# Two-layer trunk: gated convolution mixer, dilated attention and feed-forward blocks

A Trainium2 kernel in raw Bass, and a series of changes to it. Each change is traced through the code, then its result is given.

Weights stream as slabs of 1024 columns through a ring of four slots: the sync engine loads `w_stage`, the scalar engine writes the rounded half `w_hi`, Pool writes the remainder `w_lo`, and the tensor engine multiplies both halves and counts each finished slab in `w_used`. In the first layer the vector engine sums most of the 31-wide convolution taps into `acc`. For chunks 0 and 1 the scalar engine also writes tap products into two halves of `mixed`, and Pool adds these under `tap_product` and `tap_added`. The second layer runs attention in four rounds of two heads, with scores, softmax and values passing between the engines through eight PSUM banks. Every order between engines is an explicit semaphore, and many dependent steps inside the vector engine use the `link` counter.

## The inputs

The reference program's inputs, by name, type and shape:

~~~text
x: float32 [1, 512, 1024]
positions: int32 [1, 512]
ev_w_in: float32 [1, 1024, 2048]
ev_conv_w: float32 [1, 31, 512]
ev_conv_b: float32 [1, 512]
ev_conv_ln_g: float32 [1, 512]
ev_conv_ln_b: float32 [1, 512]
ev_sgu_ln_g: float32 [1, 512]
ev_sgu_ln_b: float32 [1, 512]
ev_w_spatial: float32 [1, 8, 128, 128]
ev_b_spatial: float32 [1, 8, 128]
ev_w_out: float32 [1, 1024, 1024]
od_w_qkv: float32 [1, 1024, 9216]
od_w_out: float32 [1, 1024, 1024]
ffn_w_gate: float32 [2, 1024, 2816]
ffn_w_up: float32 [2, 1024, 2816]
ffn_w_down: float32 [2, 2816, 1024]
ln_g: float32 [2, 2, 1024]
ln_b: float32 [2, 2, 1024]
~~~

## The kernel

This version passes the check below. Parts that the changes do not touch are left out, as marked.

~~~python
from contextlib import ExitStack
import numpy as np
import concourse.bass as bass
from concourse import mybir
F32 = mybir.dt.float32
F32R = mybir.dt.float32r
I32 = mybir.dt.int32
ACT = mybir.ActivationFunctionType
ALU = mybir.AluOpType
AXX = mybir.AxisListType.X
P = 128
D_MODEL = 1024
SEQ = 512
TILES = SEQ // P
KD = D_MODEL // P
CONV_CH = D_MODEL // 2
CONV_WIDTH = 31
PAD = CONV_WIDTH - 1
CC = CONV_CH // P
SGU_GROUPS = 8
GROUP_CH = CONV_CH // SGU_GROUPS
HEADS = 8
DH = 128
ROT = DH // 4
ROPE_THETA = 500000.0
NG = 3
DIL = 4
FFN = 2816
KF = FFN // P
ALPHA = 4.0 ** 0.25
EPS = 1e-5
SCALE = float(DH) ** -0.5
MASKED = -3.0e38
SLAB = 1024
RING = 4
N_IN, N_OUT, N_UP, N_DOWN, N_ATT = 16, 8, 2 * KF, KF, 72
S_IN = 0
# ... lines 38 to 40 left out
S_ATT = S_DOWN0 + N_DOWN
# ... lines 42 to 44 left out
N_SLABS = S_DOWN1 + N_DOWN
HEADS_ROUND = 2
ROUND_SLABS = 2 * (HEADS_ROUND * NG + NG)
ROUNDS_BODY = 2
TURNS = HEADS // (HEADS_ROUND * ROUNDS_BODY)
BLOCKS_A = 2 * TILES - 1
BLOCKS = BLOCKS_A + 2 * TILES
C_MASKA, C_MASKB, C_L, C_LT, C_R, C_UT, C_FREQ, C_SIGN = 0, 512, 1024, 1536, 2048, 2052, 2180, 2181
N_CONST = 2182
TWO_PI = 2.0 * np.pi
BIG = 2048.0
PI_A = (6.25, 17.0 / 512.0)
# ... lines 57 to 61 left out
ROUND_MAGIC = 1.5 * 2.0 ** 23
PI_SAFE = 3.1415925
def constant_table():
# ... lines 65 to 78 left out
    c[:, C_FREQ] = np.tile(freq, P // half)
    c[:, C_SIGN] = np.tile(np.concatenate([-np.ones(half), np.ones(half)]), P // ROT)
    return c
def trunk(nc, x, positions, ev_w_in, ev_conv_w, ev_conv_b, ev_conv_ln_g, ev_conv_ln_b, ev_sgu_ln_g,
# ... lines 83 to 85 left out
    with ctx:
        def sb(name, shape, dt=F32, scope=ctx):
            return scope.enter_context(nc.sbuf_tensor(name, shape, dt))
        def sem(name):
            return ctx.enter_context(nc.semaphore(name))
# ... lines 91 to 112 left out
        ps = [ctx.enter_context(nc.psum_tensor(f"ps{j}", [P, 512], F32)) for j in range(8)]
# ... lines 114 to 197 left out
        mean_done = sem("mean_done")
        xc_set = sem("xc_set")
        sq_set = sem("sq_set")
        var_done = sem("var_done")
        std_set = sem("std_set")
# ... lines 203 to 227 left out
        v_copied = sem("v_copied")
        far_turned = sem("far_turned")
        angles_set = sem("angles_set")
        tables_set = sem("tables_set")
        diff_set = sem("diff_set")
        diff_exp = sem("diff_exp")
        fac_set = sem("fac_set")
        fac_turned = sem("fac_turned")
        fac_copied = sem("fac_copied")
        probs_set = sem("probs_set")
        pt_done = sem("pt_done")
        pt_copied = sem("pt_copied")
        o_done = sem("o_done")
        near_copied = sem("near_copied")
        o_set = sem("o_set")
        othi_set = sem("othi_set")
        ot_set = sem("ot_set")
        block = ctx.enter_context(nc.Block())
        dve_taps = (12, 19)
        pool_taps = [(c, w) for c in range(2) for w in range(dve_taps[c], CONV_WIDTH)]
        chunk_taps = [CONV_WIDTH - n for n in dve_taps]
        def conv_taps(slab):
            start = 3 * (slab - 6)
            stop = start + 3 if slab < 15 else len(pool_taps)
            return [(n, *pool_taps[n]) for n in range(start, stop)] if 6 <= slab <= 15 else []
        class Link:
            def __init__(self, eng, which):
                self.eng, self.sem, self.n = eng, which, 0
            def mark(self, ins):
                ins.then_inc(self.sem, 1)
                self.n = self.n + 1
                return self.n
            def wait(self, value=None):
                self.eng.wait_ge(self.sem, self.n if value is None else value)
        def slab_view(slab):
            def chunks(w):
                return w.rearrange("(k p) n -> p k n", p=P)
            def cols(w, c):
                return chunks(w)[:, :, c * P:(c + 1) * P]
            def square(w, k, c0):
                return chunks(w)[:, k:k + 2, c0:c0 + 512]
            def rows(w, k):
                return chunks(w)[:, k:k + 1, :]
            if slab < S_OUT0:
                s = slab - S_IN
                if s < 8:
                    return cols(ev_w_in[0], CC * (s % 2) + s // 2)
                if s < 12:
                    return square(ev_w_in[0], 2 * (s - 8), 3 * CONV_CH)
                return cols(ev_w_in[0], 2 * CC + s - 12)
            if slab < S_UP0:
                s = slab - S_OUT0
                if s < 4:
                    return square(ev_w_out[0], CC + 2 * (s % 2), 512 * (s // 2))
                return rows(ev_w_out[0], s - 4)
            if S_DOWN0 <= slab < S_ATT:
                return rows(ffn_w_down[0], slab - S_DOWN0)
            if S_OUT1 <= slab < S_UP1:
                return rows(od_w_out[0], slab - S_OUT1)
            if slab >= S_DOWN1:
                return rows(ffn_w_down[1], slab - S_DOWN1)
            raise ValueError("this slab is addressed in its loop")
        @block.sync
        def _(sp):
            def load_view(slab, turns, view):
                slot = slab % RING
                if slab >= RING:
                    sp.wait_ge(w_lo_ready, slab - RING + 1 + RING * turns)
                dst = w_stage[slot][:, :].rearrange("p (k n) -> p k n", k=view.shape[1])
                sp.dma_start(dst, view).then_inc(w_loaded[slot], 16)
            def load(slab):
                load_view(slab, 0, slab_view(slab))
            def load_ln(e, layer, which):
                if e:
                    sp.wait_ge(x_normed, 4 * e)
                    sp.wait_ge(x_normed_end, 4 * e)
                for dst, src in ((norm_g, ln_g), (norm_b, ln_b)):
                    sp.dma_start(dst[:, :], src[layer, which:which + 1, :].partition_broadcast(P)
                                 ).then_inc(ln_loaded[e], 16)
# ... lines 307 to 329 left out
            def load_up(first, layer):
                gate_up = [w[layer].rearrange("(k p) (s n) -> p k s n", p=P, n=P) for w in (ffn_w_gate, ffn_w_up)]
                with sp.Fori(0, N_UP // RING) as t:
                    for j in range(RING):
                        load_view(first + j, t, gate_up[j % 2][:, :, 2 * t + j // 2, :])
            def load_down(first, layer, e):
                rows = ffn_w_down[layer].rearrange("(k p) n -> p k n", p=P)
                load(first)
                load(first + 1)
                load_ln(e, layer, 1)
                with sp.Fori(0, (N_DOWN - 2) // RING) as t:
                    for j in range(RING):
                        load_view(first + 2 + j, t, rows[:, bass.ds(RING * t + 2 + j, 1), :])
# ... lines 343 to 374 left out
        def _(pool):
            pool.memset(ones[:, :], 1.0 / CONV_CH).then_inc(ones_set, 1)
            pool.memset(eps[:, :], EPS).then_inc(ones_set, 1)
            pool.memset(a_pad[:, :, 0:PAD], 0.0).then_inc(pad_set, 1)
            def split_low(slab, turns=0):
                pool.wait_ge(w_hi_ready, slab + 1 + RING * turns)
                pool.tensor_tensor(w_lo[slab % RING][:, :], w_stage[slab % RING][:, :],
                                   w_hi[slab % RING][:, :].bitcast(F32), ALU.subtract).then_inc(w_lo_ready, 1)
            def add_shift(e, i):
                for half in range(2):
                    xh = x_res[:, i, half * 512:(half + 1) * 512]
                    pool.wait_ge(x_gained, 4 * e + 2 * i + half + 1)
                    pool.tensor_tensor(xh, xh, norm_b[:, half * 512:(half + 1) * 512], ALU.add).then_inc(x_normed, 1)
            def norm(e, following):
                if e < 3:
                    split_low(following)
                add_shift(e, 0)
                add_shift(e, 1)
                if e < 3:
                    for j in range(1, RING):
                        split_low(following + j)
            for slab in range(S_UP0):
                split_low(slab)
                for n, c, w in conv_taps(slab):
# ... lines 399 to 401 left out
                    if n:
                        pool.wait_ge(tap_added, n)
                    pool.tensor_tensor(acc[:, c, :], acc[:, c, :], mixed[:, n % 2, :], ALU.add).then_inc(tap_added, 1)
            norm(0, S_UP0)
            def feed_forward(up, down, e):
                with pool.Fori(1, N_UP // RING) as t:
                    for j in range(RING):
                        split_low(up + j, t)
                with pool.Fori(0, N_DOWN // RING) as t:
                    for j in range(RING):
                        split_low(down + j, t)
                for slab in range(down + N_DOWN // RING * RING, down + N_DOWN):
                    split_low(slab)
                norm(e, down + N_DOWN)
# ... lines 416 to 424 left out
        def _(pe):
            def slab_ready(slab, turns=0):
                pe.wait_ge(w_lo_ready, slab + 1 + RING * turns)
            def columns(slab, bank, tiles=(0, TILES)):
                hi, lo = (w[slab % RING][:, :].rearrange("p (k n) -> p k n", n=P) for w in (w_hi, w_lo))
                at = slice(tiles[0] * P, tiles[1] * P)
                for k in range(KD):
                    pe.matmul(ps[bank][:, at], hi[:, k, :], xt_hi[:, k, at], start=(k == 0), stop=False)
                    pe.matmul(ps[bank][:, at], hi[:, k, :], xt_lo[:, k, at], start=False, stop=False)
                    last = pe.matmul(ps[bank][:, at], lo[:, k, :], xt_hi[:, k, at], start=False, stop=(k == KD - 1))
                return last
            def columns_behind_norm(first, banks, e, turn=True, turns=0):
                pe.wait_ge(xt_set, 2 * TILES * (e + 1) + 4)
                for j, bank in enumerate(banks):
                    slab_ready(first + j, turns)
                    columns(first + j, bank, (0, 2))
                    if turn and j < 2:
                        turn_x(e + 1, 2 + j)
                pe.wait_ge(xt_set, 2 * TILES * (e + 2))
                for j, bank in enumerate(banks):
                    columns(first + j, bank, (2, TILES)).then_inc(w_used, 1)
            def tokens(slab, base, width, bank, t_hi, t_lo, tile, first, end):
                hi, lo = (w[slab % RING][:, base:base + width] for w in (w_hi, w_lo))
                o = ps[bank][:, 0:width]
                pe.matmul(o, t_hi[:, tile * P:(tile + 1) * P], hi, start=first, stop=False)
                pe.matmul(o, t_hi[:, tile * P:(tile + 1) * P], lo, start=False, stop=False)
                return pe.matmul(o, t_lo[:, tile * P:(tile + 1) * P], hi, start=False, stop=end)
# ... lines 452 to 515 left out
            for pair in range(CC):
                if pair == CC - 1:
                    pe.wait_ge(xc_set, CC)
                for n in range(TILES):
                    for h in (2 * pair, 2 * pair + 1):
# ... lines 521 to 525 left out
            def gating_rows(half):
                for s in range(2):
                    slab = S_OUT0 + 2 * half + s
                    slab_ready(slab)
                    if half == 0:
                        pe.wait_ge(mixlo_set, 2 * s + 2)
                        if s == 1:
                            for c in range(CC):
                                pe.wait_ge(sq_set, c + 1)
                                last = pe.matmul(ps[7][:, :], ones[:, :], acc[:, c, :], start=(c == 0),
                                                 stop=(c == CC - 1))
# ... lines 537 to 543 left out
            def both_halves(slab, t_hi, t_lo, row, i, first, end):
                for half in range(2):
                    last = tokens(slab, 512 * half, 512, i + 4 * half, t_hi[:, row, :], t_lo[:, row, :], i, first, end)
                return last
            def whole_rows(slab, t_hi, t_lo, row, first=False):
                slab_ready(slab)
                for i in range(TILES):
                    last = both_halves(slab, t_hi, t_lo, row, i, first, False)
                last.then_inc(w_used, 1)
# ... lines 553 to 556 left out
            def finish_tiles(e, slab, t_hi, t_lo, row):
                for j in range(3):
                    slab_ready(slab + j)
                for i in range(TILES):
                    for j in range(3):
                        last = both_halves(slab + j, t_hi, t_lo, row + j, i, False, j == 2)
                        if i == TILES - 1:
                            last.then_inc(w_used, 1)
                            if j == 1 and e < 3:
                                turn_x(e + 1, 0)
                    if i < TILES - 1:
# ... lines 568 to 575 left out
            def feed_forward(layer, up, down, e):
                done = layer * KF
                def product(slab, t, bank):
                    slab_ready(slab, t)
                    columns(slab, bank).then_inc(w_used, 1)
                columns_behind_norm(up, (0, 4, 1), e - 1)
                product(up + 3, 0, 5)
                with pe.Fori(1, N_UP // RING) as t:
                    for j in range(2):
                        pe.wait_ge(hid_set, done + 2 * t + j - 1)
                        product(up + 2 * j, t, j)
                        product(up + 2 * j + 1, t, 4 + j)
                for k in range(KF - 3):
                    pe.wait_ge(ht_set, done + k + 1)
                    if k == 0:
                        pe.wait_ge(hid_set, done + KF)
                    whole_rows(down + k, ht_hi, ht_lo, k, k == 0)
                pe.wait_ge(ht_set, done + KF)
                finish_tiles(e, down + KF - 3, ht_hi, ht_lo, KF - 3)
# ... lines 595 to 600 left out
            with pe.Fori(0, TURNS) as turn:
                for r in range(ROUNDS_BODY):
# ... lines 603 to 606 left out
                    def scores(s):
                        h, g = divmod(s, NG)
                        q, key = qk[:, s % 2, 0, :], qk[:, s % 2, 1, :]
                        pe.wait_ge(qk_set, rnd * n_qk + s + 1)
                        if h == 1 and g < 2:
                            pe.wait_ge(max_set, rnd * 2 * HEADS_ROUND + g + 1)
                        for i in range(TILES):
                            lhs = q[:, i * P:(i + 1) * P]
                            if g:
                                c = (i % 2) * 2 * P + (g - 1) * P
                                last = pe.matmul(ps[6 + i // 2][:, c:c + P], lhs, key[:, i * P:(i + 1) * P],
                                                 start=True, stop=True)
                            elif i == 0:
                                last = pe.matmul(ps[4][:, P:2 * P], lhs, key[:, 0:P], start=True, stop=True)
                            else:
                                c = (i % 2) * 2 * P
                                last = pe.matmul(ps[4 + i // 2][:, c:c + 2 * P], lhs,
                                                 key[:, (i - 1) * P:(i + 1) * P], start=True, stop=True)
                        last.then_inc(far_done if g else near_done, 1)
                    for s in range(n_qk):
                        if s >= 2:
                            pe.wait_ge(qk_copied, rnd * n_qk + s - 1)
                        if r == 0 and s == 0:
                            columns_behind_norm(first, (0, 1), 1, False, passed)
                        else:
                            for c in range(2):
                                slab = first + 2 * s + c
                                slab_ready(slab, passed)
                                columns(slab, 2 * (s % 2) + c).then_inc(w_used, 1)
                        if s:
                            scores(s - 1)
                    for g in range(NG):
                        for a in range(2):
                            slab = first + 2 * n_qk + 2 * g + a
                            slab_ready(slab, passed)
                            for i in range(TILES):
                                if a == 0 and g == 0 and i % 2 == 0:
                                    pe.wait_ge(qk_copied, rnd * n_qk + n_qk - 1 + i // 2)
                                elif a == 0 and g:
                                    pe.wait_ge(v_copied, (rnd * NG + g - 1) * TILES + i + 1)
                                cols = slice(i * P, (i + 1) * P) if g == 0 else slice(i, SEQ, DIL)
                                o = ps[i][:, 0:HEADS_ROUND * DH]
                                for k in range(4):
                                    hi, lo = (w[slab % RING][:, k * 256:(k + 1) * 256] for w in (w_hi, w_lo))
                                    t_hi, t_lo = (t[:, 4 * a + k, cols] for t in (xt_hi, xt_lo))
                                    pe.matmul(o, t_hi, hi, start=(a == 0 and k == 0), stop=False)
                                    pe.matmul(o, t_hi, lo, start=False, stop=False)
                                    last = pe.matmul(o, t_lo, hi, start=False, stop=(a == 1 and k == 3))
                                if a == 1 and i < TILES - 1:
                                    last.then_inc(v_done, 1)
                            last.then_inc(w_used, 1)
                            if g == 0 and a == 0:
                                scores(n_qk - 1)
                        if g == 1:
# ... lines 661 to 672 left out
                    def turn_probs(h):
                        for q in range(4):
                            if h == 0:
                                pe.wait_ge(probs_set, rnd * HEADS_ROUND + 1)
                            else:
                                pe.wait_ge(probs_set, rnd * HEADS_ROUND + 2)
                                pe.wait_ge(pt_copied, (rnd * HEADS_ROUND + h - 1) * 4 + q + 1)
                            for b in range(4 * q, min(4 * q + 4, BLOCKS)):
                                last = pe.transpose(ps[4 + q][:, (b % 4) * P:(b % 4 + 1) * P],
                                                    probs[:, h, b * P:(b + 1) * P], ident[:, :])
                            last.then_inc(pt_done, 1)
                    def values(h):
# ... lines 685 to 689 left out
                        for j in range(TILES):
                            w = min(2, TILES - j) * P
                            if j % 2 == 0:
                                pe.wait_ge(pt_copied, n + j // 2 + 1)
# ... lines 694 to 696 left out
                        for j in range(TILES):
                            b = BLOCKS_A + 2 * j
                            pe.wait_ge(pt_copied, n + (b + 1) // 4 + 1)
                            for g in range(2):
                                last = pe.matmul(far[:, j * P:(j + 1) * P], v_att[:, 1 + g, j, hd],
                                                 probs_t[:, (b + g) * P:(b + g + 1) * P],
                                                 start=(j == 0 and g == 0), stop=(g == 1), skip_group_check=True)
                        last.then_inc(o_done, 1)
                    turn_probs(0)
                    values(0)
                    turn_probs(1)
                    values(1)
                    pe.wait_ge(o_set, (rnd + 1) * HEADS_ROUND)
            pe.wait_ge(ot_set, HEADS)
            for k in range(HEADS - 3):
# ... lines 712 to 715 left out
        def _(act):
            def split_high(slab, turns=0):
                act.wait_ge(w_loaded[slab % RING], 16 * (slab // RING + 1) + 16 * turns)
                if slab >= RING:
                    act.wait_ge(w_used, slab - RING + 1 + RING * turns)
                act.activation(w_hi[slab % RING][:, :], w_stage[slab % RING][:, :], ACT.Copy).then_inc(w_hi_ready, 1)
            def x_high(e, i):
                for half in range(2):
                    act.wait_ge(xt_turned, 2 * TILES * e + 2 * i + half + 1)
                    act.activation(xt_hi[:, 4 * half:4 * half + 4, i * P:(i + 1) * P],
                                   ps[i + 4 * half][:, :].rearrange("p (c n) -> p c n", n=P), ACT.Copy
                                   ).then_inc(xt_hi_set, 1)
            def norm(e, following):
                if e < 3:
                    split_high(following)
                for i in range(TILES):
                    n = e * TILES + i
                    act.wait_ge(row_summed, n + 1)
                    act.activation(xt_lo[:, :, i * P:(i + 1) * P], x_res[:, i, :].rearrange("p (c n) -> p c n", n=P),
                                   ACT.Square, bias=neg_mean[:, i:i + 1], accum_out=sq_sum[:, i:i + 1]
                                   ).then_inc(ln_sq, 1)
                    act.wait_ge(ln_sq, n + 1)
                    act.activation(std[:, i:i + 1], sq_sum[:, i:i + 1], ACT.Sqrt, bias=eps[:, 0:1],
                                   scale=1.0 / D_MODEL).then_inc(ln_std, 1)
                    if i and e < 3:
                        if i >= 2:
                            split_high(following + i - 1)
                        x_high(e + 1, i - 1)
                    act.wait_ge(ln_scale, n + 1)
                    act.activation(x_res[:, i, :], x_res[:, i, :], ACT.Identity, bias=shift[:, i:i + 1],
                                   scale=rstd[:, i:i + 1]).then_inc(x_scaled, 1)
                if e < 3:
                    split_high(following + 3)
                    x_high(e + 1, TILES - 1)
            act.wait_ge(ones_set, 2)
            for i in range(TILES):
                x_high(0, i)
                if i == 1:
                    split_high(0)
            for slab in range(1, RING):
                split_high(slab)
            for n, table in enumerate((sin_t, cos_t)):
                act.wait_ge(angles_set, n + 1)
                for q in range(TILES):
                    last = act.activation(table[:, q * P:(q + 1) * P], rot_tmp[ROT * q:ROT * (q + 1), 3 - n, :], ACT.Sin)
                last.then_inc(tables_set, 1)
            def multiply_taps(slab):
                for n, c, w in conv_taps(slab):
                    if w == dve_taps[c]:
                        act.wait_ge(a_set, c + 1)
                    if n >= 2:
                        act.wait_ge(tap_added, n - 1)
                    at = c * CONV_WIDTH + w
                    act.activation(mixed[:, n % 2, :], a_pad[:, c, w:w + SEQ], ACT.Copy, scale=par[:, at:at + 1]
                                   ).then_inc(tap_product, 1)
            def split_and_taps(slab):
                split_high(slab)
                multiply_taps(slab)
            for c in range(CC):
                act.wait_ge(w_used, S_IN + 2 * c + 2)
                if c >= 2:
                    act.wait_ge(a_set, c - 1)
                act.activation(sig[:, c % 2, :], ps[2 * (c % 2) + 1][:, :], ACT.Sigmoid).then_inc(sig_set, 1)
                if c == 0:
                    act.wait_ge(par_turned, 1)
                    act.activation(par[:, :], ps[4][:, 0:CC * CONV_WIDTH + 12], ACT.Copy).then_inc(par_set, 1)
                    act.wait_ge(par_set, 1)
                split_and_taps(2 * c + 4)
                split_and_taps(2 * c + 5)
            for slab in range(12, 15):
                split_and_taps(slab)
            for i in range(TILES):
                if i < TILES - 1:
                    act.wait_ge(v_in, i + 1)
                else:
                    act.wait_ge(w_used, S_IN + 12)
                act.activation(v_tok[:, i, :], ps[4 + i][:, :], ACT.Gelu).then_inc(v_gelu, 1)
            act.wait_ge(v_var, TILES)
            act.activation(std[:, 0:TILES], mean_var[:, :, 1], ACT.Sqrt, bias=eps[:, 0:1]).then_inc(v_std, 1)
            split_and_taps(15)
            for c in range(CC):
                act.wait_ge(w_used, S_IN + 12 + c + 1)
                act.activation(u_t[:, c, :], ps[c][:, :], ACT.Gelu).then_inc(u_set, 1)
                split_high(16 + c)
            for c in range(CC):
                act.wait_ge(xc_set, c + 1)
                act.activation(acc[:, c, :], a_pad[:, c, 0:SEQ], ACT.Square).then_inc(sq_set, 1)
            for c in range(CC):
                act.wait_ge(g_set, c + 1)
                act.activation(mix_hi[:, CC + c, :], mixed[:, c % 2, :], ACT.Copy).then_inc(mixhi_set, 1)
            split_high(20)
            act.wait_ge(var_done, 1)
            act.activation(sig[:, 0, :], ps[7][:, :], ACT.Sqrt, bias=eps[:, 0:1]).then_inc(std_set, 1)
            gain, offset = CC * CONV_WIDTH + 4, CC * CONV_WIDTH + 8
            for c in range(CC):
                act.wait_ge(y_set, c + 1)
                if c >= 2:
                    act.wait_ge(mixlo_set, CC + c - 1)
                act.activation(mixed[:, c % 2, :], a_pad[:, c, 0:SEQ], ACT.Silu, scale=par[:, gain + c:gain + c + 1],
                               bias=par[:, offset + c:offset + c + 1]).then_inc(silu_set, 1)
                act.wait_ge(silu_set, c + 1)
                act.activation(mix_hi[:, c, :], mixed[:, c % 2, :], ACT.Copy).then_inc(mixhi_set, 1)
                if c < 3:
                    split_high(21 + c)
            norm(0, S_UP0)
            def feed_forward(layer, up, down, e):
                done = layer * KF
                def chunk(t, j):
                    n = done + 2 * t + j
                    act.wait_ge(w_used, up + 4 * t + 2 * j + 1)
                    if not (layer == 0 and isinstance(t, int) and t + j == 0):
                        act.wait_ge(ht_set, n)
                    act.activation(hidden[:, 0, :], ps[j][:, :], ACT.Silu).then_inc(gate_set, 1)
                    split_high(up + 4 + 2 * j, t)
                    act.wait_ge(hid_set, n + 1)
                    act.activation(ht_hi[:, bass.ds(2 * t + j, 1), :], hidden[:, :, :], ACT.Copy).then_inc(hthi_set, 1)
                    split_high(up + 5 + 2 * j, t)
                for j in range(2):
                    chunk(0, j)
                with act.Fori(1, N_UP // RING) as t:
                    for j in range(2):
                        chunk(t, j)
                with act.Fori(0, (N_DOWN - RING) // RING) as t:
                    for j in range(RING):
                        split_high(down + RING + j, t)
                for slab in range(down + N_DOWN // RING * RING, down + N_DOWN):
                    split_high(slab)
                norm(e, down + N_DOWN)
            feed_forward(0, S_UP0, S_DOWN0, 1)
            with act.Fori(0, TURNS) as turn:
                for r in range(ROUNDS_BODY):
# ... lines 847 to 850 left out
                    def copy_qk(s):
                        g = s % NG
                        act.wait_ge(w_used, first + 2 * s + 2 + RING * passed)
                        for c in range(2):
                            src = ps[2 * (s % 2) + c][:, :]
                            dst = qk[:, s % 2, c, :]
                            if g:
                                src = src.rearrange("p (m r) -> p r m", r=DIL)
                                dst = dst.rearrange("p (r m) -> p r m", r=DIL)
                            if s >= 2 and c == 0:
                                act.wait_ge(*((far_done, rnd * 2 * HEADS_ROUND + 2 * ((s - 2) // NG) + (s - 2) % NG)
                                              if (s - 2) % NG else
                                              (near_done, rnd * HEADS_ROUND + (s - 2) // NG + 1)))
                            last = act.activation(dst, src, ACT.Copy)
                        last.then_inc(qk_copied, 1)
                    def exps(h, far):
                        n = rnd * 2 * HEADS_ROUND + 2 * h + far
                        act.wait_ge(max_set, n + 1)
                        st = st_far if far else st_near
                        for i in range(TILES):
                            if far:
                                p = probs[:, h, (BLOCKS_A + 2 * i) * P:(BLOCKS_A + 2 * i + 2) * P]
                            else:
                                p = probs[:, h, max(0, 2 * i - 1) * P:(2 * i + 1) * P]
                            last = act.activation(p, p, ACT.Exp, bias=st[:, 0, h, i:i + 1], scale=SCALE,
                                                  accum_out=st[:, 1, h, i:i + 1])
                        last.then_inc(exp_set, 1)
                    for s in range(n_qk):
                        copy_qk(s)
                        split_high(first + 2 * s + 4, passed)
                        split_high(first + 2 * s + 5, passed)
                        if s in (1, 4):
                            exps(s // NG, 0)
# ... lines 884 to 886 left out
                    for g in range(NG):
                        slab = first + 2 * n_qk + 2 * g
                        if g:
                            split_high(slab + 4, passed)
                        for i in range(TILES):
                            if i < TILES - 1:
                                act.wait_ge(v_done, (rnd * NG + g) * (TILES - 1) + i + 1)
                            else:
                                act.wait_ge(w_used, slab + 2 + RING * passed)
                            act.activation(v_att[:, g, i, :], ps[i][:, 0:HEADS_ROUND * DH], ACT.Copy
# ... lines 897 to 903 left out
                    for h in range(HEADS_ROUND):
# ... lines 905 to 914 left out
                        act.activation(o_near[:, :], ps[2 * h][:, :], ACT.Copy).then_inc(near_copied, 1)
                        act.wait_ge(o_set, rnd * HEADS_ROUND + h + 1)
                        act.activation(ot_hi[:, bass.ds(rnd * HEADS_ROUND + h, 1), :],
                                       o_sum[:, :].rearrange("p (a n) -> p a n", a=1), ACT.Copy).then_inc(othi_set, 1)
# ... lines 919 to 923 left out
        def _(dve):
# ... lines 925 to 945 left out
            def norm_scale(e, i):
                dve.wait_ge(ln_std, e * TILES + i + 1)
                link.mark(dve.reciprocal(rstd[:, i:i + 1], std[:, i:i + 1]))
                link.wait()
                dve.tensor_tensor(shift[:, i:i + 1], neg_mean[:, i:i + 1], rstd[:, i:i + 1], ALU.mult
                                  ).then_inc(ln_scale, 1)
# ... lines 952 to 964 left out
            def norm(e):
                for i in range(TILES):
                    norm_in(e, i)
                    if i:
                        norm_gain(e, i - 1)
                    norm_scale(e, i)
                    if i and e < 3:
                        x_low(e + 1, i - 1)
                norm_gain(e, TILES - 1)
                if e < 3:
                    x_low(e + 1, TILES - 1)
# ... lines 976 to 980 left out
            def turns_of(src, scale, phase):
                link.mark(dve.tensor_scalar(k, src, scale, phase, ALU.mult, ALU.add))
                link.wait()
                link.mark(dve.tensor_scalar(k, k, ROUND_MAGIC, None, ALU.add))
                link.wait()
                link.mark(dve.tensor_scalar(k, k, -ROUND_MAGIC, None, ALU.add))
                link.wait()
            def take(dst, src, part):
                link.mark(dve.scalar_tensor_tensor(out=dst, in0=k, scalar=-part, in1=src, op0=ALU.mult, op1=ALU.add))
                link.wait()
# ... lines 991 to 1004 left out
            for n, phase in enumerate((0.0, 0.25)):
# ... lines 1006 to 1009 left out
                take(r, r, PI_B3)
                link.mark(dve.tensor_scalar(r, r, phase * TWO_PI, PI_SAFE, ALU.add, ALU.min))
                link.wait()
                dve.tensor_scalar(r, r, -PI_SAFE, None, ALU.max).then_inc(angles_set, 1)
            dve.wait_ge(tables_set, 2)
            link.mark(dve.tensor_scalar(sin_t[:, :], sin_t[:, :], cst[0:ROT, C_SIGN:C_SIGN + 1], None, ALU.mult))
            def gate_in(c):
                dve.wait_ge(sig_set, c + 1)
                dve.tensor_tensor(a_pad[:, c, PAD:PAD + SEQ], ps[2 * (c % 2)][:, :], sig[:, c % 2, :], ALU.mult
                                  ).then_inc(a_set, 1)
            self_tap = {}
            def taps(*steps):
                for c, w in steps:
                    src = a_pad[:, c, w:w + SEQ]
                    weight = par[:, c * CONV_WIDTH + w:c * CONV_WIDTH + w + 1]
                    bias = par[:, CC * CONV_WIDTH + c:CC * CONV_WIDTH + c + 1]
                    if w == 0:
                        ins = dve.tensor_scalar(acc[:, c, :], src, weight, bias, ALU.mult, ALU.add)
                    else:
                        link.wait(self_tap[c])
                        ins = dve.scalar_tensor_tensor(out=acc[:, c, :], in0=src, scalar=weight, in1=acc[:, c, :],
                                                       op0=ALU.mult, op1=ALU.add)
                    if c < 2 and w == dve_taps[c] - 1:
                        ins.then_inc(sum_begun, 1)
                    elif w == CONV_WIDTH - 1:
                        ins.then_inc(acc_set, 1)
                    else:
                        self_tap[c] = link.mark(ins)
            gate_in(0)
            dve.wait_ge(wsp_loaded, 16)
            for half in range(2):
                dve.wait_ge(wsp_turned, half + 1)
                dve.tensor_tensor(wsp_t[:, 4 * half:4 * half + 4, :],
                                  ps[5 + half][:, :].rearrange("p (h n) -> p h n", n=P),
                                  cst[:, C_UT:C_UT + P].unsqueeze(1).broadcast_to([P, 4, P]), ALU.mult).then_inc(wsp_set, 1)
            dve.wait_ge(a_set, 1)
            dve.wait_ge(par_set, 1)
            taps(*((0, w) for w in range(dve_taps[0])))
            gate_in(1)
            dve.wait_ge(a_set, 2)
            taps(*((1, w) for w in range(dve_taps[1] - 8)))
            gate_in(2)
            dve.wait_ge(a_set, 3)
            ahead = 8
            taps(*(step for w in range(ahead) for step in ((1, dve_taps[1] - 8 + w), (2, w))))
            gate_in(3)
            dve.wait_ge(a_set, 4)
            rest = [(2, w) for w in range(ahead, CONV_WIDTH)] + [(3, w) for w in range(CONV_WIDTH)]
            rest.sort(key=lambda step: step[1] - (ahead if step[0] == 2 else 0))
            before, between = 38, 3
            taps(*rest[:before])
            rest = rest[before:]
            def some_taps():
                taps(*rest[:between])
                del rest[:between]
            dve.wait_ge(sgu_loaded, 16 * (2 + SGU_GROUPS))
            for i in range(TILES):
                dve.wait_ge(v_gelu, i + 1)
                link.mark(dve.bn_stats(stats[:, 6 * (i % 2):6 * (i % 2) + 6], v_tok[:, i, :]))
                link.wait()
                dve.bn_aggr(mean_var[:, i, :], stats[:, 6 * (i % 2):6 * (i % 2) + 6]).then_inc(v_var, 1)
            for i in range(TILES):
                if i == 0:
                    dve.wait_ge(v_var, TILES)
                link.mark(dve.scalar_tensor_tensor(out=v_tok[:, i, :], in0=v_tok[:, i, :], scalar=mean_var[:, i, 0:1],
                                                   in1=sgu_g[:, :], op0=ALU.subtract, op1=ALU.mult))
            dve.wait_ge(v_std, 1)
            link.mark(dve.reciprocal(rstd[:, 0:TILES], std[:, 0:TILES]))
            link.wait()
            for i in range(TILES):
                dve.scalar_tensor_tensor(out=v_tok[:, i, :], in0=v_tok[:, i, :], scalar=rstd[:, i:i + 1],
                                         in1=sgu_b[:, :], op0=ALU.mult, op1=ALU.add).then_inc(v_set, 1)
            taps(*rest)
            dve.wait_ge(mean_done, 1)
            for c in range(CC):
                dve.tensor_tensor(a_pad[:, c, 0:SEQ], acc[:, c, :], ps[7][:, :], ALU.subtract).then_inc(xc_set, 1)
            for c in range(CC):
                dve.wait_ge(sv_done, c + 1)
                dve.wait_ge(u_set, c + 1)
                if c >= 2:
                    dve.wait_ge(mixhi_set, c - 1)
                    dve.wait_ge(mixlo_set, c - 1)
                link.mark(dve.tensor_tensor(mixed[:, c % 2, :].rearrange("p (n t) -> p n t", t=P),
                                            ps[4 + c][:, :].rearrange("p (n t) -> p n t", t=P),
                                            b_sp[:, c, :].unsqueeze(1).broadcast_to([P, TILES, P]), ALU.add))
                link.wait()
# ... lines 1096 to 1101 left out
            link.wait()
            dve.wait_ge(sq_set, CC)
            for c in range(CC):
                dve.tensor_tensor(a_pad[:, c, 0:SEQ], a_pad[:, c, 0:SEQ], sig[:, 0, :], ALU.mult).then_inc(y_set, 1)
            for c in range(CC):
                dve.wait_ge(mixhi_set, CC + c + 1)
# ... lines 1108 to 1110 left out
            def feed_forward(layer, e):
                done = layer * KF
                with dve.Fori(0, N_UP // RING) as t:
                    for j in range(2):
                        n = done + 2 * t + j
                        dve.wait_ge(gate_set, n + 1)
                        dve.wait_ge(w_used, (S_UP1 if layer else S_UP0) + 4 * t + 2 * j + 2)
                        dve.tensor_tensor(hidden[:, 0, :], ps[4 + j][:, :], hidden[:, 0, :], ALU.mult
                                          ).then_inc(hid_set, 1)
                        dve.wait_ge(hthi_set, n + 1)
                        dve.tensor_tensor(ht_lo[:, bass.ds(2 * t + j, 1), :], hidden[:, :, :],
                                          ht_hi[:, bass.ds(2 * t + j, 1), :].bitcast(F32), ALU.subtract
                                          ).then_inc(ht_set, 1)
                norm(e)
# ... lines 1125 to 1130 left out
            with dve.Fori(0, TURNS) as turn:
                for r in range(ROUNDS_BODY):
# ... lines 1133 to 1135 left out
                    def rotate(s):
# ... lines 1137 to 1142 left out
                        def order(a):
                            return a.rearrange("p (m r) -> p r m", r=DIL) if g else a
                        def dst(a):
                            return a.rearrange("p (r m) -> p r m", r=DIL) if g else a
                        for c in range(2):
                            ins = dve.tensor_tensor(dst(rot_a[:, c, :]), dst(qk[0:ROT, s % 2, c, :]), order(cosv), ALU.mult)
# ... lines 1149 to 1232 left out
                    for h in range(HEADS_ROUND):
# ... lines 1234 to 1243 left out
                        dve.tensor_tensor(o_sum[:, :].rearrange("p (m r) -> p m r", r=DIL),
                                          ps[2 * h + 1][:, :].rearrange("p (r m) -> p m r", r=DIL),
                                          o_near[:, :].rearrange("p (m r) -> p m r", r=DIL), ALU.add).then_inc(o_set, 1)
                        dve.wait_ge(othi_set, rnd * HEADS_ROUND + h + 1)
                        at = bass.ds(rnd * HEADS_ROUND + h, 1)
# ... lines 1249 to 1253 left out
_INS = ["x", "positions", "ev_w_in", "ev_conv_w", "ev_conv_b", "ev_conv_ln_g", "ev_conv_ln_b", "ev_sgu_ln_g",
        "ev_sgu_ln_b", "ev_w_spatial", "ev_b_spatial", "ev_w_out", "od_w_qkv", "od_w_out", "ffn_w_gate",
        "ffn_w_up", "ffn_w_down", "ln_g", "ln_b"]
def kernel(**inputs):
# ... lines 1258 to 1262 left out
    for name, value in given:
        a = np.ascontiguousarray(value)
        arrays[f"in_{name}_dram"] = a
        args.append(nc.dram_tensor(f"in_{name}_dram", a.shape, mybir.dt.from_np(a.dtype), kind="ExternalInput").ap())
    args.append(nc.dram_tensor("out_0_dram", (1, SEQ, D_MODEL), F32, kind="ExternalOutput").ap())
# ... lines 1268 to 1271 left out
~~~

## The check

Each version is built for the chip and then run in the instruction-level simulator with its race detector on. The run must end, and the outputs must be finite and agree with the reference within bounds. A version can fail by a data race (a PSUM bank conflict among them), a semaphore race, a deadlock, NaN or inf, wrong values, a read of memory that it has not written, or a refusal by the build. The simulator fills memory that was never written with NaN and refuses most reads of bytes that still belong to an earlier tile.

## Change 1, to the kernel above

~~~diff
--- before.py
+++ after.py
@@ -629,6 +629,8 @@
                         if r == 0 and s == 0:
                             columns_behind_norm(first, (0, 1), 1, False, passed)
                         else:
+                            if r and s == 1:
+                                pe.wait_ge(o_set, rnd * HEADS_ROUND)
                             for c in range(2):
                                 slab = first + 2 * s + c
                                 slab_ready(slab, passed)
@@ -782,17 +784,20 @@
                     act.wait_ge(par_set, 1)
                 split_and_taps(2 * c + 4)
                 split_and_taps(2 * c + 5)
-            for slab in range(12, 15):
-                split_and_taps(slab)
+            split_and_taps(12)
+            split_and_taps(13)
+            split_high(14)
             for i in range(TILES):
                 if i < TILES - 1:
                     act.wait_ge(v_in, i + 1)
                 else:
                     act.wait_ge(w_used, S_IN + 12)
                 act.activation(v_tok[:, i, :], ps[4 + i][:, :], ACT.Gelu).then_inc(v_gelu, 1)
+            multiply_taps(14)
+            split_high(15)
             act.wait_ge(v_var, TILES)
             act.activation(std[:, 0:TILES], mean_var[:, :, 1], ACT.Sqrt, bias=eps[:, 0:1]).then_inc(v_std, 1)
-            split_and_taps(15)
+            multiply_taps(15)
             for c in range(CC):
                 act.wait_ge(w_used, S_IN + 12 + c + 1)
                 act.activation(u_t[:, c, :], ps[c][:, :], ACT.Gelu).then_inc(u_set, 1)
@@ -1056,7 +1061,7 @@
             dve.wait_ge(a_set, 4)
             rest = [(2, w) for w in range(ahead, CONV_WIDTH)] + [(3, w) for w in range(CONV_WIDTH)]
             rest.sort(key=lambda step: step[1] - (ahead if step[0] == 2 else 0))
-            before, between = 38, 3
+            before, between = 46, 1
             taps(*rest[:before])
             rest = rest[before:]
             def some_taps():
@@ -1068,6 +1073,7 @@
                 link.mark(dve.bn_stats(stats[:, 6 * (i % 2):6 * (i % 2) + 6], v_tok[:, i, :]))
                 link.wait()
                 dve.bn_aggr(mean_var[:, i, :], stats[:, 6 * (i % 2):6 * (i % 2) + 6]).then_inc(v_var, 1)
+                some_taps()
             for i in range(TILES):
                 if i == 0:
                     dve.wait_ge(v_var, TILES)
~~~

The change moves slab 14's tap products and slab 15's split around the Gelus, re-spaces the vector engine's taps with `some_taps` in the statistics loop, and adds an `o_set` wait on the tensor engine. Two things are to be checked: whether every tap is still issued once, in matching order on `tap_product` and `tap_added`, and whether the added `o_set` count is reached without needing later tensor work.

`conv_taps` lists 31 taps: three for each of slabs 6 to 14 and taps 27 to 30 for slab 15. The scalar queue now runs `split_high(14)`, the Gelus, `multiply_taps(14)`, `split_high(15)`, the Sqrt and `multiply_taps(15)`, so products 24 to 30 come once, ascending. Product n waits for `tap_added` n - 1, Pool's add n - 2 from the same half of `mixed`.

Pool's `split_low(14)` needs `w_hi_ready` 15, raised ahead of the Gelus. The last Gelu and `split_high(15)` both need `w_used` 12, which covers slabs 0 to 11. The Sqrt's `v_var` 4 needs the four Gelus and vector taps whose `a_set` is already awaited. The 54 steps of `rest` go out as 46, four single ones and 4, in list order, each but (3, 0) behind `self_tap[c]`.

The added wait asks for `rnd * HEADS_ROUND`. The round before ends on the tensor engine with `pe.wait_ge(o_set, (rnd + 1) * HEADS_ROUND)`, the same number, so the count is there on arrival and no later matmul feeds it.

Verdict: it passes the check.

Result: the version passed the check.

## Change 2, on top of change 1

~~~diff
--- before.py
+++ after.py
@@ -629,8 +629,6 @@
                         if r == 0 and s == 0:
                             columns_behind_norm(first, (0, 1), 1, False, passed)
                         else:
-                            if r and s == 1:
-                                pe.wait_ge(o_set, rnd * HEADS_ROUND)
                             for c in range(2):
                                 slab = first + 2 * s + c
                                 slab_ready(slab, passed)
@@ -809,6 +807,10 @@
                 act.wait_ge(g_set, c + 1)
                 act.activation(mix_hi[:, CC + c, :], mixed[:, c % 2, :], ACT.Copy).then_inc(mixhi_set, 1)
             split_high(20)
+            split_high(21)
+            for c in range(CC):
+                act.wait_ge(xc_set, c + 1)
+                act.activation(acc[:, c, :], a_pad[:, c, 0:SEQ], ACT.Square).then_inc(sq_set, 1)
             act.wait_ge(var_done, 1)
             act.activation(sig[:, 0, :], ps[7][:, :], ACT.Sqrt, bias=eps[:, 0:1]).then_inc(std_set, 1)
             gain, offset = CC * CONV_WIDTH + 4, CC * CONV_WIDTH + 8
@@ -820,8 +822,8 @@
                                bias=par[:, offset + c:offset + c + 1]).then_inc(silu_set, 1)
                 act.wait_ge(silu_set, c + 1)
                 act.activation(mix_hi[:, c, :], mixed[:, c % 2, :], ACT.Copy).then_inc(mixhi_set, 1)
-                if c < 3:
-                    split_high(21 + c)
+            split_high(22)
+            split_high(23)
             norm(0, S_UP0)
             def feed_forward(layer, up, down, e):
                 done = layer * KF
~~~

The change drops the `o_set` wait, adds a loop of Squares into `acc` after `split_high(21)`, and places `split_high(22)` and `split_high(23)` after the Silu loop. Two things are to be checked: whether each write of `acc` and increment of `sq_set` is ordered against the matmuls reading `acc` into `ps[7]`, and whether `split_high(21)` awaits a `w_used` count reachable at that point.

The first loop of Squares raises `sq_set` to 4, and `pe.wait_ge(sq_set, c + 1)` admits the four matmuls of `ones` with `acc` into `ps[7]`, in the `s == 1` pass of slab 17. The second loop stands behind `split_high(21)`, which awaits `w_used` 21 - 4 + 1 = 18, the release of slab 17. The Trainium skill, page "TensorE: Matmul & The Clock Gate", states that MATMULs complete in program order. At 18, the reads of `acc` and the first Squares are therefore over.

The rewrite stores the same squares, and `sq_set` rises to 8 where waits ask for 4 at most. The second loop's reads of `a_pad` precede the product that overwrites it, since that product takes `sig[:, 0, :]`, which the Sqrt writes later on the strict-FIFO scalar queue.

`w_used` 18 needs `mixlo_set` 4 and `sq_set` 4, fed by scalar lines already issued, and slabs 16 and 17, split by `split_high(16 + c)`. `split_high(22)` and `split_high(23)` await 19 and 20, for slabs 18 and 19, split in the same loop. The dropped `o_set` wait asked for the count that the round before ends by awaiting, so it added no order.

Verdict: it passes the check.

Result: the version passed the check.

## Change 3, to the kernel above

~~~diff
--- before.py
+++ after.py
@@ -249,7 +249,7 @@
         def conv_taps(slab):
             start = 3 * (slab - 6)
             stop = start + 3 if slab < 15 else len(pool_taps)
-            return [(n, *pool_taps[n]) for n in range(start, stop)] if 6 <= slab <= 15 else []
+            return [(n, *pool_taps[n]) for n in range(start, min(stop, len(pool_taps)))] if slab >= 6 else []
         class Link:
             def __init__(self, eng, which):
                 self.eng, self.sem, self.n = eng, which, 0
@@ -790,9 +790,11 @@
                 else:
                     act.wait_ge(w_used, S_IN + 12)
                 act.activation(v_tok[:, i, :], ps[4 + i][:, :], ACT.Gelu).then_inc(v_gelu, 1)
+            multiply_taps(14)
+            split_high(15)
             act.wait_ge(v_var, TILES)
             act.activation(std[:, 0:TILES], mean_var[:, :, 1], ACT.Sqrt, bias=eps[:, 0:1]).then_inc(v_std, 1)
-            split_and_taps(15)
+            multiply_taps(15)
             for c in range(CC):
                 act.wait_ge(w_used, S_IN + 12 + c + 1)
                 act.activation(u_t[:, c, :], ps[c][:, :], ACT.Gelu).then_inc(u_set, 1)
~~~

The change rewrites the bounds in `conv_taps`, and issues `multiply_taps(14)` and `split_high(15)` after the Gelus, with `multiply_taps(15)` following the Sqrt. Two things are to be checked: whether the scalar engine issues each tap's product into `mixed` exactly once, and whether `conv_taps` gives an empty list for every slab from 16 on in the loop over `range(S_UP0)`.

`conv_taps(14)` still gives taps 24, 25 and 26: start 24, stop min(27, 31). The loop over slabs 12 to 14 issues their products, and the added `multiply_taps(14)` issues them again. The first product 26 writes `mixed[:, 0, :]` after `tap_added` 25. The repeated product 24 writes the same half after `tap_added` 23.

A count of 25 proves adds 0 to 24 and so products up to 24. No tap semaphore is awaited between the two writes that covers product 26 or Pool's read of it. The repeated write to `mixed` is unordered: a data race, and on a chip Pool could read product 24 in place of 26.

For slab 16 the list is not empty: start 30, stop 31, so tap 30 returns; slab 17 starts at 33 and gives none. Pool would add tap 30 twice. That second fault is met later, since Pool reaches it behind `split_low(16)`, which awaits `w_hi_ready` 17. The seventeenth increment is `split_high(16)`, queued after the repeated products on the strict-FIFO scalar engine.

Verdict: it fails with a data race.

Result: the version failed with a data race.

~~~text
RaceCondition: Single-core race (core 0)
WRITE(mixed) without proper synchronization with prior op WRITE(mixed) which is Activation instruction #63, but this WRITE is only synchronized with Activation instructions through #61.
Prior Instruction I-5670 : ACT Activation wait:S[tap_added]>=25 out=[dt.float32@mixed_set:[[1024, 128], [1, 512]]] in=[dt.float32@a_pad_set+568:[[2168, 128], [1, 512]], 0, dt.float32@par_set+57:[[136, 128], [1, 1]], 0] func=ActivationFunctionType.Copy  update:S[tap_product]++1
Current Instruction I-5680 : ACT Activation wait:S[tap_added]>=23 out=[dt.float32@mixed_set:[[1024, 128], [1, 512]]] in=[dt.float32@a_pad_set+566:[[2168, 128], [1, 512]], 0, dt.float32@par_set+55:[[136, 128], [1, 1]], 0] func=ActivationFunctionType.Copy  update:S[tap_product]++1
~~~

## Change 4, to the kernel above

~~~diff
--- before.py
+++ after.py
@@ -249,7 +249,7 @@
         def conv_taps(slab):
             start = 3 * (slab - 6)
             stop = start + 3 if slab < 15 else len(pool_taps)
-            return [(n, *pool_taps[n]) for n in range(start, stop)] if 6 <= slab <= 15 else []
+            return [(n, *pool_taps[n]) for n in range(start, min(stop, len(pool_taps)))] if slab >= 6 else []
         class Link:
             def __init__(self, eng, which):
                 self.eng, self.sem, self.n = eng, which, 0
~~~

The change replaces the upper slab limit in `conv_taps` with a clamp of the range to `len(pool_taps)`, for every slab from 6 on. Two things are to be checked: whether the slabs that `split_and_taps` handles keep the taps they had, and whether the Pool loop over `range(S_UP0)` adds each entry of `pool_taps` to `acc` exactly once.

`split_and_taps` handles slabs 4 to 15. Slabs 4 and 5 still give an empty list. Slabs 6 to 14 stop at 3 * (slab - 6) + 3, which reaches 27 and stays under 31, and slab 15 runs from 27 to 31. The scalar engine's 31 products are the ones it had.

Pool's loop over `range(S_UP0)` goes beyond slab 15. For slab 16, start is 30 and the clamped stop is 31, so `(30, 1, 30)` is listed again; slab 17 starts at 33 and is empty. After `split_low(16)` Pool adds `mixed[:, 0, :]` into `acc[:, 1, :]` a second time.

Its guard is `pool.wait_ge(tap_added, n)` with n = 30, the same value the first add of tap 30 awaited. Adds 0 to 29 already satisfy it, while the first add of tap 30 raises the count to 31. The second read of `acc` is thus not ordered behind the first add's write: a data race. A Q7 core runs its own partitions in order, but chunk 1 could still hold that product twice.

Verdict: it fails with a data race.

Result: the version failed with a data race.

~~~text
RaceCondition: Single-core race (core 0)
READ(acc) without proper synchronization with prior op WRITE(acc) which is Pool instruction #55, but this READ is only synchronized with Pool instructions through #54.
Prior Instruction I-781 :  PL TensorTensor wait:S[tap_added]>=30 out=[dt.float32@acc_set+512:[[2048, 128], [1, 512]]] in=[dt.float32@acc_set+512:[[2048, 128], [1, 512]], dt.float32@mixed_set:[[1024, 128], [1, 512]]] op=AluOpType.add  update:S[tap_added]++1
Current Instruction I-786 :  PL TensorTensor wait:S[tap_added]>=30 out=[dt.float32@acc_set+512:[[2048, 128], [1, 512]]] in=[dt.float32@acc_set+512:[[2048, 128], [1, 512]], dt.float32@mixed_set:[[1024, 128], [1, 512]]] op=AluOpType.add  update:S[tap_added]++1
~~~

## Change 5, on top of change 1

~~~diff
--- before.py
+++ after.py
@@ -629,8 +629,6 @@
                         if r == 0 and s == 0:
                             columns_behind_norm(first, (0, 1), 1, False, passed)
                         else:
-                            if r and s == 1:
-                                pe.wait_ge(o_set, rnd * HEADS_ROUND)
                             for c in range(2):
                                 slab = first + 2 * s + c
                                 slab_ready(slab, passed)
~~~

The change removes the tensor engine's wait on `o_set` ahead of the second projection step in the later round of each turn. Two things are to be checked: whether another wait orders the reads of `ps[2]` and `ps[3]` into `o_near` and `o_sum` before `columns` rewrites those banks, and whether the `o_set` count in that wait covers both heads of the preceding round.

At `s` = 1 `columns` writes banks 2 * (1 % 2) + c, that is `ps[2]` and `ps[3]`. In the round before, head 1 reads `ps[2 * h]` = `ps[2]` into `o_near` on the scalar engine and `ps[2 * h + 1]` = `ps[3]` into `o_sum` on the vector engine. The `o_sum` addition takes `o_near` as an input and raises `o_set` when it completes, so its increment stands behind both bank reads.

Each round's last tensor statement is `pe.wait_ge(o_set, (rnd + 1) * HEADS_ROUND)`. It stands inside `for r in range(ROUNDS_BODY)`, so the tensor engine passes it before any projection of the next round, and both banks are free by then.

For the count, `o_set` gains one per head and two per round: 2, 4, 6, 8 over the four rounds. The removed wait applied to `r` = 1, rounds 1 and 3, and asked for 2 and 6. Rounds 0 and 2 end by awaiting exactly 2 and 6, which takes in heads 0 and 1 of the round just finished. The removed line added no order.

Verdict: it passes the check.

Result: the version passed the check.

## Change 6, on top of change 5

~~~diff
--- before.py
+++ after.py
@@ -1071,7 +1071,6 @@
                 link.mark(dve.bn_stats(stats[:, 6 * (i % 2):6 * (i % 2) + 6], v_tok[:, i, :]))
                 link.wait()
                 dve.bn_aggr(mean_var[:, i, :], stats[:, 6 * (i % 2):6 * (i % 2) + 6]).then_inc(v_var, 1)
-                some_taps()
             for i in range(TILES):
                 if i == 0:
                     dve.wait_ge(v_var, TILES)
~~~

The change removes the `some_taps()` call from the vector engine's statistics loop, so those taps are issued later by `taps(*rest)`. Two things are to be checked: whether `taps(*rest)` issues every remaining tap once and in chain order before `acc` is consumed, and whether the `stats` and `mean_var` accesses stay ordered by `link` and `v_var` without taps between them.

With `before` = 46 the first slice of `rest` ends at (2, 30), (3, 22), and the slice left over is (3, 23) to (3, 30). Without the call nothing is deleted from it, so `taps(*rest)` issues all eight, ascending. (3, 23) waits for `self_tap[3]`, recorded at (3, 22), and each further step waits for the mark before it. `acc_set` is raised by (2, 30) and then by (3, 30), each the final update of its chunk. The vector engine's own use of `acc`, the subtraction into `a_pad`, is queued after `taps(*rest)` and behind `mean_done`.

In the statistics loop `bn_stats` i writes half i % 2 of `stats`, `link.wait()` waits for its mark, and `bn_aggr` reads that half. Rewriting a half at i + 2 comes after the `link.wait()` for `bn_stats` i + 1, an instruction queued behind `bn_aggr` i on a strict-FIFO engine. The four columns of `mean_var` raise `v_var` to 4. Both the scalar Sqrt and the vector loop that follows wait for `TILES` = 4, so neither access relied on the taps.

Verdict: it passes the check.

Result: the version passed the check.
